# A change to a kernel

A Trainium2 kernel in Tile. Each change is traced through the code before it is run; then its result is given, and at the end why.

## The inputs

From the reference program:

~~~python
D_MODEL = 1024
BATCH = 1
SEQ = 512
DEPTH = 2
CHUNK = 64
N_MEM = 256
D_FF = 2816
NORM_EPS = 1e-6
RWKV_HEADS = 8
RWKV_HEAD_DIM = 64
RWKV_WIDTH = RWKV_HEADS * RWKV_HEAD_DIM
DECAY_LORA = 64
AAA_LORA = 64
MV_LORA = 32
GATE_LORA = 128
RWKV_LN_EPS = 64e-5
GLA_HEADS = 4
GLA_DK = 64
GLA_DV = 128
GLA_KW = GLA_HEADS * GLA_DK
GLA_VW = GLA_HEADS * GLA_DV
GLA_GATE_LORA = 16
GLA_TAU = 16.0
CONV_WIDTH = 4
XA_HEADS = 4
XA_HEAD_DIM = 128
XA_WIDTH = XA_HEADS * XA_HEAD_DIM
N_BRANCH = 3
BRANCH_WIDTH = 512
RWKV_COLS = 3 * RWKV_WIDTH + DECAY_LORA + AAA_LORA + GATE_LORA
GLA_QKV_COLS = 2 * GLA_KW + GLA_VW
GLA_COLS = GLA_QKV_COLS + GLA_GATE_LORA + GLA_VW
GATE_COLS = N_BRANCH * D_MODEL
W_IN_COLS = RWKV_COLS + GLA_COLS + XA_WIDTH + GATE_COLS
kernel_name = 'hybrid_rwkv7_gla_memattn_macaron'
~~~

The reference program's inputs, by name, type and shape:

~~~text
x: float32 [1, 512, 1024]
mem: float32 [1, 256, 1024]
ffn1_norm: float32 [2, 1024]
ffn1_w_in: float32 [2, 1024, 5632]
ffn1_w_out: float32 [2, 2816, 1024]
mix_norm: float32 [2, 1024]
mem_norm: float32 [2, 1024]
w_in: float32 [2, 1024, 6928]
rwkv_mu: float32 [2, 1792]
rwkv_w0: float32 [2, 512]
rwkv_w2: float32 [2, 64, 512]
rwkv_a0: float32 [2, 512]
rwkv_a2: float32 [2, 64, 512]
rwkv_g2: float32 [2, 128, 512]
rwkv_k_k: float32 [2, 512]
rwkv_k_a: float32 [2, 512]
rwkv_r_k: float32 [2, 8, 64]
rwkv_ln_w: float32 [2, 512]
rwkv_ln_b: float32 [2, 512]
rwkv_v0: float32 [1, 512]
rwkv_v1: float32 [1, 512, 32]
rwkv_v2: float32 [1, 32, 512]
gla_conv: float32 [2, 4, 1024]
gla_a_up: float32 [2, 16, 256]
gla_a_bias: float32 [2, 256]
gla_norm: float32 [2, 512]
xa_w_kv: float32 [2, 1024, 1024]
w_branch: float32 [2, 3, 512, 1024]
w_out: float32 [2, 1024, 1024]
ffn2_norm: float32 [2, 1024]
ffn2_w_in: float32 [2, 1024, 5632]
ffn2_w_out: float32 [2, 2816, 1024]
final_norm: float32 [1024]
~~~

## The kernel

This version passes the check below. Parts that the changes do not touch are left out, as marked.

~~~python
import math
from contextlib import ExitStack
import numpy as np
import concourse.bacc as bacc
import concourse.bass as bass
import concourse.tile as tile
from concourse import mybir
from concourse.bass_utils import run_bass_kernel_spmd
F32 = mybir.dt.float32
F32R = mybir.dt.float32r
I32 = mybir.dt.int32
AF = mybir.ActivationFunctionType
ALU = mybir.AluOpType
AX = mybir.AxisListType
PSUM = bass.MemoryType.PSUM
P = 128
T = 512
D = 1024
KD = 8
L = 2
NMEM = 256
NFB = 11
H = 256
# ... lines 24 to 29 left out
COLS = {}
_n = 0
for _name, _w in (("ffn1_norm", 8), ("mix_norm", 8), ("mem_norm", 8), ("ffn2_norm", 8), ("mu", 14), ("w0", 4),
                  ("a0", 4), ("k_k", 4), ("k_a", 4), ("r_k", 4), ("ln_w", 4), ("ln_b", 4), ("v0", 4), ("conv", 32),
                  ("a_bias", 2), ("gla_norm", 4), ("final_norm", 8)):
    COLS[_name] = _n
    _n += _w
NPAR = _n
CONST = {}
# ... lines 39 to 45 stand in the diff
NRW = CONST["reset"][0]
def constants():
    c = np.zeros((P, NCONST), np.float32)
    def put(name, a):
        o, w = CONST[name]
        c[:, o:o + w] = a
    i = np.arange(P)[:, None]
    j = np.arange(P)[None, :]
    same = (i // 64) == (j // 64)
# ... lines 55 to 61 stand in the diff
    for q in range(2):
        for e in range(2):
            st = np.where(((i < 64) == (e == 1)) & (q == 1), s ^ 60, s)
            ma.append(st < (t ^ 60 if q else t))
            mr.append(st <= t)
# ... lines 67 to 72 stand in the diff
    for b in (4, 8, 16, 32):
        put(f"lev{b}", (j // (2 * b) == i // (2 * b)) & (j // b != i // b))
    put("reset", (np.arange(512)[None, :] % 64) != 0)
    return c
class Tile:
    def __init__(self, pool, shape, dt, name, tag, bufs):
        self.pool, self.shape, self.dt, self.name, self.tag, self.bufs = pool, shape, dt, name, tag, bufs
        self.real, self.users, self.writes, self.reads, self.runs = None, [], [], [], ([], [])
        self.before, self.gone, self.free = (), None, False
# ... lines 82 to 85 left out
def regroup(pattern, shape, sizes):
    def parse(side):
        groups, inside = [], None
        for w in side.replace("(", " ( ").replace(")", " ) ").split():
            if w == "(":
                inside = []
            elif w == ")":
                groups.append(inside)
                inside = None
            elif inside is None:
                groups.append([w])
            else:
                inside.append(w)
# ... lines 99 to 109 left out
class View:
    def __init__(self, tile, dt, steps, rows, at):
        self.tile, self.dt, self.steps, self.rows, self.at = tile, dt, steps, rows, at
        self.flat = tile.pool.space is not None and tile.pool.space == bass.MemoryType.DRAM
    def step(self, name, args, kw, **new):
        a = dict(dt=self.dt, rows=self.rows, at=self.at)
        a.update(new)
        return View(self.tile, a["dt"], self.steps + ((name, args, kw),), a["rows"], a["at"])
    def __getitem__(self, key):
        if not isinstance(key, tuple):
            key = (key,)
        if self.flat:
            return self.step("__getitem__", (key if len(key) > 1 else key[0],), {}, at=self.at[key])
        r = range(*self.rows)[key[0]]
        return self.step("__getitem__", (key,), {}, rows=(r.start, r.stop), at=self.at[key[1:]])
    def rearrange(self, pattern, **sizes):
        shape = (self.at.shape if self.flat else (self.rows[1] - self.rows[0], *self.at.shape))
        apart, order, out = regroup(pattern, shape, sizes)
        if not self.flat:
            apart, order, out = apart[1:], [o - 1 for o in order[1:]], out[1:]
        return self.step("rearrange", (pattern,), sizes, at=self.at.reshape(apart).transpose(order).reshape(out))
    def unsqueeze(self, d):
        return self.step("unsqueeze", (d,), {}, at=np.expand_dims(self.at, d - 1))
    def to_broadcast(self, shape):
        return self.step("to_broadcast", (shape,), {}, at=np.broadcast_to(self.at, shape[1:]))
    def lattice(self, offset, dims):
        at = offset + sum(np.arange(n).reshape([-1] + [1] * (len(dims) - 1 - i)) * s for i, (s, n) in enumerate(dims))
        assert not self.steps and at.min() >= 0 and at.max() < self.at.size
        return self.step("lattice", (offset, dims), {}, at=at)
# ... lines 139 to 150 left out
    def n(self):
        return self.at.size
# ... lines 153 to 155 left out
    def area(self):
        lo, hi = int(self.at.min()), int(self.at.max()) + 1
        mask = None
        if hi - lo > self.at.size:
            mask = np.zeros(hi, bool)
            mask[self.at.reshape(-1)] = True
        return self.rows[0], self.rows[1], lo, hi, mask
def overlap(a, b):
# ... lines 164 to 168 left out
    m = np.ones(hi - lo, bool)
# ... lines 170 to 173 left out
class Pool:
    def __init__(self, rec, name, bufs, space, ctx):
        self.rec, self.name, self.bufs, self.space, self.tags, self.tiles = rec, name, bufs, space, {}, []
        self.real, self.before, self.under = None, list(rec.closed), list(rec.open)
        rec.open.append(self)
        if ctx is not None:
            ctx.callback(self.close)
    def tile(self, shape, dt, name, tag, bufs=None, free=False):
        bufs = bufs or self.bufs
        t = Tile(self, shape, dt, name, tag, bufs)
        t.free = free
        ring = self.tags.setdefault(tag, [])
        t.before = [self.rec.gone(ring[-bufs])] if len(ring) >= bufs and not free else list(self.before)
        if free:
            own = self.tags.setdefault((tag, self.rec.part), [])
            if len(own) >= bufs:
                t.before.append(self.rec.gone(own[-bufs]))
            own.append(t)
        ring.append(t)
        self.tiles.append(t)
        at = np.arange(math.prod(shape[1:])).reshape(shape[1:])
        if self.space == bass.MemoryType.DRAM:
            return View(t, dt, (), (0, 1), np.arange(math.prod(shape)).reshape(shape))
        return View(t, dt, (), (0, shape[0]), at)
    def enter(self):
        if self.real is None:
# ... lines 200 to 204 left out
            self.rec.entered.append(self)
        return self.real
    def close(self):
        self.rec.open.remove(self)
        op = self.rec.op(None, "close", None, [self.rec.gone(t) for t in self.tiles] +
                         [c for c in self.rec.closed if self in c.pool.under])
        op.pool = self
        self.rec.closed.append(op)
class Op:
    def __init__(self, n, engine, what, call, deps):
        self.n, self.engine, self.what, self.call = n, engine, what, call
        self.deps, self.kind, self.pool, self.tile = deps, 1, None, None
        self.busy = self.took = self.start = 0.0
        self.mode = self.table = self.takes = self.pipe = None
# ... lines 219 to 223 left out
class Recorder:
    ENGINES = ("tensor", "vector", "scalar", "gpsimd", "sync")
    def __init__(self, tc):
        self.tc, self.ops, self.open, self.closed, self.entered, self.kind = tc, [], [], [], [], 0
        self.part, self.loose, self.tiles = None, False, 1
        for e in self.ENGINES:
            setattr(self, e, Engine(self, e))
    def op(self, engine, what, call, deps):
        o = Op(len(self.ops), engine, what, call, dict.fromkeys(deps))
        o.kind, o.loose = self.kind, self.loose
        self.ops.append(o)
# ... lines 235 to 240 left out
    def add(self, engine, what, a, k):
# ... lines 242 to 250 left out
        for v, writes in [(v, False) for v in ins] + [(v, True) for v in outs]:
            t, area = v.tile, v.area()
            if t.free and not t.users:
# ... lines 254 to 265 left out
            else:
# ... lines 267 to 273 left out
                (t.writes if writes else t.reads).append((o, area))
            if not t.users or t.users[-1] is not o:
                t.users.append(o)
# ... lines 277 to 279 left out
    def cost(self, o, ins, outs, a, k):
        out = outs[0] if outs else None
        col = any(v.n == 1 and not v.flat for v in ins[1:])
        psum = any(v.psum for v in ins)
        if o.engine == "tensor":
            n = out.n
            wide = ins[0].n > 64
            if o.what == "transpose":
                o.busy, o.took = 109, 275
            elif ins[0].dt == F32R:
                o.busy = n / 2.4 + 13.7
                o.took = n / 2.4 + 177
# ... lines 292 to 298 stand in the diff
            o.mode = (o.what != "transpose" and ins[0].dt == F32R, up(ins[0].rows[1] - ins[0].rows[0]), up(ins[0].n))
        elif o.engine == "vector":
            n = max(v.n for v in ins + outs)
            if o.what == "reciprocal":
                o.took = 130 + 6.3 * n
            elif o.what == "tensor_tensor_scan":
                o.took = 139 + 2.11 * n
            elif o.what == "memset":
# ... lines 307 to 310 left out
            o.busy = max(o.took - 80, 60)
        elif o.engine == "scalar":
            n = out.n
            o.took = 0.83 * n + (166 if psum else 207) + (90 if col else 0) + (95 if "accum_out" in k else 0)
            o.busy = o.took - 90 + (100 if "accum_out" in k else 0)
            o.table = {AF.Tanh: "exp", AF.Exp: "exp", AF.Sqrt: "sqrt", AF.Ln: "ln", AF.Silu: "silu",
                       AF.Sigmoid: "sig"}.get(a[2])
        elif o.engine == "gpsimd" and o.what == "dma_start":
            o.pipe = 4 * out.n * P / 190
            o.busy, o.took = 1000, o.pipe + 2950
        elif o.engine == "gpsimd":
            o.took = 95 + 0.84 * out.n
            o.busy = o.took
        else:
# ... lines 325 to 327 left out
            o.busy, o.took = max(440, o.pipe), o.pipe + 1450
# ... lines 329 to 339 left out
    def choose(self, ready, last, est, t):
        small = [q for q in ready if q[0] == 0]
        big = min((q for q in ready if q[0]), default=None)
        if not small:
            return big
        same = [q for q in small if q[-1].mode == last]
        if same:
            return min(same)
        if big is None or (last is not None and not last[0]):
            return min(small)
        first = min(small)
        if sum(q[-1].busy for q in small) >= 400 or t - min(est[q[-1]] for q in small) >= self.HOLD:
            return first
        return big
    def run(self, late):
        import heapq
        todo = {o: len(o.deps) for o in self.ops}
        ready, free = {e: [] for e in self.ENGINES}, dict.fromkeys(self.ENGINES, 0.0)
        wait = dict.fromkeys(self.ENGINES, None)
# ... lines 359 to 363 left out
        def slot(o):
# ... lines 365 to 371 left out
            held.setdefault(k, []).append(o)
            return False
        def put(t, what, o):
            nonlocal count
            count += 1
            heapq.heappush(events, (t, count, what, o))
        def free_up(o):
            for q in o.next:
# ... lines 380 to 383 left out
                if todo[q] == 0:
                    put(est[q], "ready", q)
        for o in self.ops:
            if not todo[o]:
                put(0.0, "ready", o)
        while events:
            t, _, what, o = heapq.heappop(events)
            touched = set()
            while True:
                if what == "ready":
                    if o.engine is None:
                        o.start = t
                        order.append(o)
                        free_up(o)
                        if o.tile is not None and o.tile.free:
                            k = o.tile.pool, o.tile.tag
                            used[k] -= 1
                            for q in held.pop(k, ()):
                                put(t + self.lag(o, q), "ready", q)
# ... lines 403 to 407 left out
                if events and events[0][0] <= t:
                    t, _, what, o = heapq.heappop(events)
                else:
                    break
            for e in touched:
                if free[e] > t:
# ... lines 414 to 432 left out
                busy = o.busy
# ... lines 434 to 436 left out
                if e == "tensor":
                    if last is not None and o.mode != last:
                        busy += 45 if o.mode[1:] == last[1:] else 92
                    last = o.mode
                if e == "scalar" and o.table is not None and o.table != table:
                    table = o.table
                    o.start += 1400
                    busy += 1400
                free[e] = t + busy
                order.append(o)
                put(free[e], "free", e)
# ... lines 448 to 450 left out
    def urgency(self, order):
        late, at = {}, 0.0
        for o in order:
            if o.engine == "tensor":
                if not o.loose:
                    late[o] = at
                at += o.busy
        for o in reversed(order):
            t = late.get(o, math.inf)
            for q in o.next:
                g = self.lag(o, q)
                took = o.took if o.pipe is None else o.pipe + (1450 if o.engine == "sync" else 2950)
                t = min(t, late[q] - (o.busy if g is None else took + g))
            late[o] = t
        for o in order:
            if late[o] == math.inf:
                late[o] = at + o.start
        return late
    def plan(self, passes=6):
# ... lines 470 to 473 left out
        for o in self.ops:
            for p in o.deps:
                p.next.append(o)
        late = {o: float(o.n) for o in self.ops}
        best = None
        for _ in range(passes):
# ... lines 480 to 484 left out
        self.end, order, self.at = best
# ... lines 486 to 498 left out
class Net:
    def __init__(self, ctx, tc, I):
        self.nc, self.I = Recorder(tc), I
# ... lines 502 to 506 left out
        self.pss = self.pool("pss", 1, space=PSUM)
        self.psy = self.pool("psy", 1, space=PSUM)
        self.dram = self.pool("dram", 1, space=bass.MemoryType.DRAM)
    def pool(self, name, bufs, ctx=None, space=None):
        return Pool(self.nc, name, bufs, space, ctx)
    def c(self, name):
        o, w = CONST[name]
        if o < P:
            return self.cst[:, o:o + w]
        return self.rwc[:, o - P:o - P + w] if o < NRW else self.mxc[:, o - NRW:o - NRW + w]
    def pcol(self, name, i):
        o = COLS[name] + i
        return self.par[:, o:o + 1]
    def hcol(self, name, i):
        o = (16 if name == "v0" else COLS[name] - COLS["w0"]) + i
        return self.half[:, o:o + 1]
    def big(self):
        return self.psb.tile([P, T], F32, name="ps_b", tag="b")
    def small(self, tag="f"):
        return self.pss.tile([P, T], F32, name="ps_" + tag, tag=tag, bufs=2 if tag == "i" else 1, free=tag != "i")
    def setup(self):
        nc, I = self.nc, self.I
        self.pars = [self.const.tile([P, NPAR], F32, name=f"par{l}", tag=f"par{l}") for l in range(L)]
        self.par = self.pars[0]
        nc.sync.dma_start(out=self.par, in_=I["par"][0])
        first = I["ffn1_in"][0][0, 0]
# ... lines 533 to 535 left out
        for k in range(KD):
            nc.sync.dma_start(out=self.x[k], in_=I["x"][k * P:(k + 1) * P, :])
        self.cst = self.const.tile([P, P], F32, name="cst", tag="cst")
        nc.sync.dma_start(out=self.cst, in_=I["cst"][:, :P])
        for l in range(1, L):
            nc.sync.dma_start(out=self.pars[l], in_=I["par"][l])
# ... lines 542 to 544 left out
        self.one = self.const.tile([P, 1], F32, name="one", tag="one")
        nc.vector.memset(self.one, 1.0)
        self.sums = {}
# ... lines 548 to 551 left out
    def layer_params(self, pool):
        nc, I, l = self.nc, self.I, self.l
        if l == 0:
            self.mem_norm(pool)
        self.omu = self.const.tile([P, 14], F32, name="omu", tag="omu")
        nc.vector.tensor_scalar(self.omu, self.par[:, COLS["mu"]:COLS["mu"] + 14], -1.0, 1.0, ALU.mult, ALU.add)
        self.half = self.const.tile([P, 20], F32, name="half", tag="half")
        for o, name, n in ((0, "w0", 16), (16, "v0", 4)):
# ... lines 560 to 574 stand in the diff
            nc.sync.dma_start(out=self.v1, in_=I["v1"][l - 1].rearrange("p (k c) -> p k c", k=4))
            self.v2 = self.stacked_weights(self.mx, "v2", I["v2"][l - 1], T)
        self.g2 = self.mx.tile([P, T], F32, name="g2", tag="g2")
        nc.sync.dma_start(out=self.g2, in_=I["g2"][l])
    def weight(self, src, kt, cols):
        nc = self.nc
        parts = []
        load, step = min(kt, 2 * T // cols), max(1, T // cols)
        for l0 in range(0, kt, load):
            nl = min(load, kt - l0)
            raw = self.load(src, l0 * cols, (l0 + nl) * cols)
            for k0 in range(0, nl, step):
# ... lines 587 to 590 left out
                nc.scalar.activation(hi, r, AF.Copy)
                nc.vector.tensor_tensor(lo, r, hi.bitcast(F32), ALU.subtract)
                for q in range(n):
                    parts.append((hi[:, q * cols:(q + 1) * cols], lo[:, q * cols:(q + 1) * cols]))
# ... lines 595 to 605 left out
        nc.tensor.matmul(ps, a[0], b[0], start=start, stop=False)
        nc.tensor.matmul(ps, a[0], b[1], start=False, stop=False)
        nc.tensor.matmul(ps, a[1], b[0], start=False, stop=stop)
        nc.kind = 0
    def split(self, hi, lo, src, scale=None):
        nc = self.nc
        if scale is None:
            nc.scalar.activation(hi, src, AF.Copy)
            nc.vector.tensor_tensor(lo, src, hi.bitcast(F32), ALU.subtract)
        else:
            nc.scalar.activation(hi, src, AF.Copy, scale=scale)
            nc.vector.scalar_tensor_tensor(lo, src, scale, hi.bitcast(F32), ALU.mult, ALU.subtract)
    def total(self, ps, name, hi, lo, src):
        nc = self.nc
        nc.scalar.activation(hi, src, AF.Copy)
        nc.vector.tensor_tensor(lo, src, hi.bitcast(F32), ALU.subtract)
        for i, a in enumerate((hi, lo)):
            nc.tensor.matmul(ps, self.sums[name], a, start=i == 0, stop=i == 1)
    def norm_in(self, name, pool):
# ... lines 625 to 628 left out
        rs, _ = self.rstd(self.x, T, D, pool)
        return [(hi[:, k, :], lo[:, k, :]) for k in range(KD)], rs
    def norm_mix(self, pool):
# ... lines 632 to 634 left out
        rs, _ = self.rstd(self.x, T, D, pool, copy=False)
# ... lines 636 to 640 left out
    def sumsq(self, xs, n, pool):
        nc = self.nc
        tag, bufs = ("fm", 2) if pool.name == "ffn" else ("sqa", 1)
        acc = pool.tile([P, n], F32, name="sqa", tag=tag, bufs=bufs)
        for k, x in enumerate(xs):
# ... lines 646 to 652 left out
    def rstd(self, xs, n, dim, pool, copy=True):
# ... lines 654 to 657 left out
        ps = self.small()
# ... lines 659 to 663 left out
        ps = self.small()
        for t in range(nt):
            nc.tensor.matmul(ps[:, t * P:(t + 1) * P], rt[:, t:t + 1].to_broadcast([P, P]), self.c("ident"),
# ... lines 667 to 673 left out
    def half_sums(self, pool, xs, norm):
        nc = self.nc
        sums = [[self.keep.tile([P, 2, 4, H], F32R, name="n12", tag=t) for t in ("yh", "yl")],
                [self.keep.tile([P, 1, 4, H], F32R, name="t3", tag=t) for t in ("kT", "vm")],
                [pool.tile([P, 1, 4, H], F32R, name="t4", tag=t, bufs=1) for t in ("t4h", "t4l")]]
        for q in range(4):
            h = pool.tile([P, 4, H], F32, name="fh", tag="fq", bufs=2)
            t = pool.tile([P, 4, H], F32, name="ts", tag="ts", bufs=2)
            for i in range(2):
                nc.scalar.activation(h[:, 2 * i:2 * i + 2, :], self.x[q + 4 * i].rearrange("p (a t) -> p a t", a=2),
                                     AF.Copy, scale=self.pcol(norm, q + 4 * i))
# ... lines 685 to 689 left out
            for (hi, lo), c0, n in zip(sums, (0, 2, 3), (2, 1, 1)):
                nc.scalar.activation(hi[:, :, q, :], t[:, c0:c0 + n, :], AF.Copy)
                nc.vector.tensor_tensor(lo[:, :, q, :], t[:, c0:c0 + n, :], hi[:, :, q, :].bitcast(F32), ALU.subtract)
        ops = {"b11": [(a[:, :H], b[:, :H]) for a, b in xs[:4]]}
        ops["b21"] = [(a[:, :H], b[:, :H]) for a, b in xs[4:]]
        ops["b22"] = [(a[:, H:], b[:, H:]) for a, b in xs[4:]]
        for n, i, j in (("n1", 0, 0), ("n2", 0, 1), ("t3", 1, 0), ("t4", 2, 0)):
            hi, lo = sums[i]
            ops[n] = [(hi[:, j, q, :], lo[:, j, q, :]) for q in range(4)]
        return ops
    def piece(self, pool, r):
# ... lines 701 to 703 left out
        self.nc.scalar.activation(hi, r, AF.Copy)
        self.nc.vector.tensor_tensor(lo, r, hi.bitcast(F32), ALU.subtract)
        return [(hi[:, q * P:(q + 1) * P], lo[:, q * P:(q + 1) * P]) for q in range(4)]
    def part(self, ps, w, xs, first):
        nc = self.nc
        nc.kind = 1
        for q in range(4):
            for i, (a, b) in enumerate(((0, 0), (0, 1), (1, 0))):
                nc.tensor.matmul(ps, w[q][a], xs[q][b], start=first and q == 0 and i == 0, stop=q == 3 and i == 2,
                                 skip_group_check=True)
        nc.kind = 0
    def ffn(self, w_in, w_out, norm, aside=None, last=False):
        nc, l = self.nc, self.l
        with ExitStack() as ctx:
# ... lines 718 to 721 left out
            for b in range(2):
                mhi = pool.tile([P, NFB, T], F32R, name="mhi", tag="mhi", bufs=1)
                mlo = pool.tile([P, NFB, T], F32R, name="mlo", tag="mlo", bufs=1)
                def whole(j):
                    src = w_in[b, j]
                    pp = self.big(), self.small("i")
                    for c0, half in (((0, 3), 0), ((2, 1), 4)):
# ... lines 729 to 780 left out
                js = list(range(NFB))
# ... lines 782 to 803 left out
    def product(self, w, xs, ps=None):
        ps = self.big() if ps is None else ps
# ... lines 806 to 812 left out
        ps = self.proj(i)
# ... lines 814 to 830 left out
            ps = self.psy.tile([P, T], F32, name="ps_y", tag="y", free=True)
# ... lines 832 to 872 left out
        two = lambda name, *w: [self.rw.tile([P, *w], F32, name=f"{name}{i}", tag=f"{name}{i}") for i in range(2)]
        self.abd = two("abd", 2, P)
        self.qs, self.S = two("qs", P), two("S", P)
# ... lines 876 to 878 left out
    def t256(self, name, bufs=1):
        return self.rw.tile([P, 256], F32, name=name, tag=name, bufs=bufs)
    def rwkv_gates(self, hp, hf, wz, r, k, v):
        nc, t1 = self.nc, self.t256
        nc.part = "gates"
        N = 256
# ... lines 885 to 906 left out
        nc.vector.tensor_tensor_scan(G, self.c("reset")[:, :N], sg, 0.0, ALU.mult, ALU.add)
# ... lines 908 to 917 left out
    def rwkv_first(self, hp, hf, r, k, v, kk, kh, a, G):
        nc, rw, t1 = self.nc, self.rw, self.t256
        nc.part = "first"
        N = 256
        ch = lambda a: a.rearrange("p (c t) -> p c t", c=4)
        E = rw.tile([P, 4, 65], F32, name="E", tag="E", bufs=2)
# ... lines 924 to 957 left out
        pss = [self.small("i") for _ in range(2)]
        nc.tiles = 2
        for c in range(4):
            for j in range(2):
                js = slice(j * 64, j * 64 + 64)
                nc.tensor.matmul(pss[j][:, c * P:(c + 1) * P], KBc[js, c, :], AR[js, c, :], start=True, stop=True)
        nc.tiles = 1
# ... lines 965 to 976 left out
        halves = ((slice(64, 128), MAp[64:128, :, :, 0, :]), (slice(0, 64), MAp[0:64, :, :, 1, :]))
# ... lines 978 to 986 left out
        ps = self.small("i")
        nc.tiles = 2
# ... lines 989 to 993 left out
        nc.tiles = 1
# ... lines 995 to 1008 left out
        ps = self.small("i")
# ... lines 1010 to 1013 left out
        ps = self.small("i")[:, :N]
# ... lines 1015 to 1043 left out
    def rwkv_second(self, hp, hf, E, AR, VU, u0, GR, Z, KBT, bv):
        nc, rw, t1 = self.nc, self.rw, self.t256
        nc.part = "second"
        N = 256
        cs = slice(hf * N, (hf + 1) * N)
        y = t1("y", 2)
        for c in range(4):
            g = hf * 4 + c
            p, par = c // 2, c % 2
# ... lines 1053 to 1060 left out
                psq = self.psy.tile([P, T], F32, name="ps_y", tag="y", free=True)
# ... lines 1062 to 1068 left out
            if g < 7:
                pst = self.small("f")
                nc.tensor.matmul(pst[:, :P], KBT[:, c, :], VU[:, c, :], start=True, stop=True)
                for j in range(2):
                    js = slice(j * 64, j * 64 + 64)
# ... lines 1074 to 1078 left out
        psy = self.psy.tile([P, T], F32, name="ps_y", tag="y", free=True)[:, :N]
        nc.tiles = 2
# ... lines 1081 to 1086 left out
        nc.tiles = 1
        nc.vector.tensor_tensor(y, psy, y, ALU.add)
        return y, bv
    def rwkv_out(self, hp, hf, y, bv):
        nc, rw, t1 = self.nc, self.rw, self.t256
        nc.part = "out"
        N = 256
# ... lines 1094 to 1107 left out
        for _ in range(3):
# ... lines 1109 to 1112 left out
        ps = self.small("f")
# ... lines 1114 to 1127 left out
    def rwkv_fill(self, rkv, fill):
        todo, made, done = list(fill), 0, None
        share = [0, 2, 2, 2, 2, 2, 2, 2, 2]
        for n in range(9):
# ... lines 1132 to 1141 left out
            for _ in range(share[n]):
# ... lines 1143 to 1146 left out
    def xa_proj(self, pool, mh, ml):
        nc, I = self.nc, self.I
        mh, ml = (a.rearrange("p a b -> p (a b)").rearrange("p (k m) -> p k m", k=KD) for a in (mh, ml))
        for k in range(KD):
            mt = self.nrm.tile([P, NMEM], F32, name="mt", tag="sq", bufs=2)
            nc.sync.dma_start(out=mt, in_=I["mem"][k * P:(k + 1) * P, :])
            self.split(mh[:, k, :], ml[:, k, :], mt, self.pcol("mem_norm", k))
        kT = pool.tile([P, 4, NMEM], F32, name="kT", tag="kT", bufs=1)
        for j in range(4):
            w = self.weight(I["w_k"][self.l, j], KD, P)
# ... lines 1157 to 1161 left out
        ps = [self.big() for _ in range(2)]
        for q in range(4):
            w = self.weight(I["w_v"][self.l, q], 2, T)
            for kk in range(2):
                k = 2 * q + kk
                for t in range(2):
                    ts = slice(t * P, (t + 1) * P)
                    self.mm3(ps[t], (mh[:, k, ts], ml[:, k, ts]), w[kk], k == 0, k == KD - 1)
        for t in range(2):
            nc.scalar.activation(vm[:, t, :], ps[t], AF.Copy, scale=self.rsmt[:, t:t + 1])
        return kT, vm
    def xa_query(self, pool, j):
        ps = self.proj(XQ + j)
        q = pool.tile([P, T], F32, name="xq", tag="xq", bufs=2)
        self.nc.scalar.activation(q, ps, AF.Copy)
        return q
    def xa_head(self, pool, j, q, kT, vm):
# ... lines 1179 to 1181 left out
        for hh in range(2):
            ps = self.small()
# ... lines 1184 to 1186 left out
            mx = pool.tile([P, 4], F32, name="mx", tag="mx", bufs=1)
            nc.vector.reduce_max(mx[:, 0:2], ps.rearrange("p (a b) -> p a b", a=2), AX.X)
            nc.vector.tensor_scalar(mx[:, 0:2], mx[:, 0:2], -sc, None, ALU.mult)
            pr = pool.tile([P, 2, NMEM], F32, name="pr", tag="pr", bufs=1)
            for t in range(2):
                nc.scalar.activation(pr[:, t, :], ps[:, t * NMEM:(t + 1) * NMEM], AF.Exp, scale=sc, bias=mx[:, t:t + 1],
                                     accum_out=mx[:, 2 + t:3 + t])
            nc.vector.reciprocal(mx[:, 2:4], mx[:, 2:4])
            for t in range(2):
                nc.vector.tensor_scalar(pr[:, t, :], pr[:, t, :], mx[:, 2 + t:3 + t], None, ALU.mult)
            ps = self.small()
# ... lines 1198 to 1202 left out
            nc.scalar.activation(pt, ps.rearrange("p (m t) -> p m t", m=2), AF.Copy)
            ps = self.small()[:, :256]
            for m in range(2):
                nc.tensor.matmul(ps, vm[:, m, j * P:(j + 1) * P], pt[:, m, :], start=m == 0, stop=m == 1)
            nc.scalar.activation(q[:, hh * 256:(hh + 1) * 256], ps, AF.Copy)
        nc.sync.dma_start(out=self.yx[j], in_=q)
    def gla_conv(self, pool, i, out):
        nc = self.nc
        nc.part = "gla"
        ps = self.proj(GQKV + i)
        a = pool.tile([P, T], F32, name="gc", tag="gc", bufs=2)
        nc.scalar.activation(a, ps, AF.Copy, scale=self.pcol("conv", 24 + i))
# ... lines 1215 to 1218 left out
    def gla_al(self, pool):
        nc = self.nc
        nc.part = "gla"
        raw = self.load(self.I["w_al"][self.l], 0, KD * 16).rearrange("p (k c) -> p k c", k=KD)
        w = self.wp.tile([P, KD, 32], F32R, name="whi", tag="whi", bufs=3)
        nc.scalar.activation(w[:, :, 0:16], raw, AF.Copy)
        nc.vector.tensor_tensor(w[:, :, 16:32], raw, w[:, :, 0:16].bitcast(F32), ALU.subtract)
        ps = self.big()
        nc.kind = 1
        for k, (hi, lo) in enumerate(self.h):
            nc.tensor.matmul(ps[0:32, :], w[:, k, :], hi, start=k == 0, stop=k == KD - 1, skip_group_check=True)
            nc.tensor.matmul(ps[0:16, :], w[:, k, 0:16], lo, start=False, stop=k == KD - 1, skip_group_check=True)
        nc.kind = 0
        return self.stacked(pool, "al", ps[0:32, :])
    def stacked(self, pool, name, src):
        nc = self.nc
        r = pool.tile([96, T], F32R, name=name, tag=name, bufs=1)
        nc.scalar.activation(r[0:32, :], src, AF.Copy)
        nc.vector.tensor_tensor(r[32:64, :], src, r[0:32, :].bitcast(F32), ALU.subtract)
        nc.scalar.activation(r[64:96, :], src, AF.Copy)
        return r
    def stacked_weights(self, pool, name, src, n):
        nc = self.nc
        raw = self.gp.tile([96, n], F32, name=name + "_f", tag=name + "_f", bufs=1)
        nc.sync.dma_start(out=raw, in_=src)
        r = pool.tile([96, n], F32R, name=name, tag=name, bufs=1)
        nc.scalar.activation(r, raw, AF.Copy)
        nc.vector.tensor_tensor(r[64:96, :], raw[64:96, :], r[64:96, :].bitcast(F32), ALU.subtract)
        return r
    def gla_decay(self, pool, hp, al):
        nc = self.nc
        nc.part = "gla"
        ps = self.small()
        nc.tensor.matmul(ps, self.aup[:, hp * P:(hp + 1) * P], al, start=True, stop=True)
        z = pool.tile([P, T], F32, name="gz", tag="gz", bufs=1)
        nc.scalar.activation(z, ps, AF.Identity, bias=self.pcol("a_bias", hp))
# ... lines 1255 to 1260 left out
        nc.vector.tensor_tensor_scan(f, self.c("reset"), z, 0.0, ALU.mult, ALU.add)
        nc.scalar.activation(e, f, AF.Exp, scale=1.0 / 16)
        nc.scalar.activation(f, f, AF.Exp, scale=-1.0 / 16)
        return e, f
    def gla_pair(self, pool, hp, al, yh, yl, between):
        nc = self.nc
        nc.part = "gla"
        t = lambda name, bufs=1: pool.tile([P, T], F32, name=name, tag=name, bufs=bufs)
        E, F = self.gla_decay(pool, hp, al)
        between()
        nc.part = "gla"
# ... lines 1272 to 1282 stand in the diff
        kh = t("gq")
        Ec = E.rearrange("p (c t) -> p c t", c=8)
        nc.vector.tensor_tensor(kh.rearrange("p (c t) -> p c t", c=8), kg.rearrange("p (c t) -> p c t", c=8),
                                Ec[:, :, 63:64].to_broadcast([P, 8, 64]), ALU.mult)
        ps = self.small("i")
        for p in range(4):
# ... lines 1289 to 1296 stand in the diff
            self.gla_conv(pool, 4 + 2 * hp + j, v)
            ps = self.small("i")
            for p in range(4):
                nc.tensor.transpose(ps[:, p * P:(p + 1) * P], v[:, p * P:(p + 1) * P], self.c("ident"))
# ... lines 1301 to 1326 stand in the diff
            if n == 0:
                nc.vector.tensor_copy(St[:, 0, :], src)
            else:
                nc.vector.scalar_tensor_tensor(St[:, n, :], St[:, n - 1, :], Ec[:, n, 63:64], src, ALU.mult, ALU.add)
        gate = []
        for j in range(2):
# ... lines 1333 to 1350 stand in the diff
            hi, lo = (q.tile([P, T], F32R, name=n, tag=n, bufs=1) for q, n in ((self.lr, "khi"), (pool, "glo")))
            self.total(ps, "ones", hi, lo, sq)
            sd = t("gc", 2)
            nc.scalar.activation(sd, ps, AF.Sqrt, bias=self.eps[:, 0:1], scale=1.0 / 128)
            ri = sd
            nc.vector.reciprocal(ri, sd)
            nc.vector.scalar_tensor_tensor(o, o, self.pcol("gla_norm", h), ri, ALU.mult, ALU.mult)
            nc.vector.tensor_tensor(o, o, gate[j], ALU.mult)
# ... lines 1359 to 1361 left out
        ps = self.proj(GATE + j * KD + m)
        nc.scalar.activation(s, ps, AF.Tanh, scale=0.5)
        return s
    def branch(self, j, m, yh, yl, first, s=None):
        nc = self.nc
        if s is None:
            s = self.gate(j, m, self.mx.tile([P, T], F32, name="gs", tag="gs", bufs=2))
        ps = self.product(self.weight(self.I["w_branch"][self.l, j, m], 4, P), [(yh[:, k, :], yl[:, k, :]) for k in range(4)])
# ... lines 1370 to 1374 left out
    def mix(self):
        nc, I, l = self.nc, self.I, self.l
        with ExitStack() as octx:
            self.mx = self.pool("mx", 1, octx)
# ... lines 1379 to 1393 left out
                        nc.sync.dma_start(out=y, in_=src[q])
                    self.split(yh[:, q, :], yl[:, q, :], y)
                return yh, yl
            with ExitStack() as ctx:
                self.lr = self.pool("lr", 1, ctx)
                xp = self.pool("xa", 1, ctx)
                def head(j):
                    self.xa_head(xp, j, self.xa_query(xp, j), kT, vm)
# ... lines 1402 to 1410 stand in the diff
                    self.gla_pair(gp, 1, al, yh, yl, self.rwkv_lora)
                    rkv = self.rwkv_rkv(0)
                self.rw = self.pool("rw", 1, ctx)
                self.rwkv_zeros()
                two = []
                def second_branch(m):
                    if m == 0:
                        two.extend(restore(self.yx))
# ... lines 1419 to 1426 left out
                eg += [self.mx.tile([P, T], F32, name="early", tag=f"eg{i}", bufs=1) for i in range(2)]
                gates = [self.gate(0, m, g) for m, g in enumerate(eg)]
                yh, yl = restore(self.yd, self.y3)
            self.mg = self.pool("mg", 1, octx)
            mhi = self.mg.tile([P, KD, T], F32R, name="mghi", tag="mghi")
            mlo = self.mg.tile([P, KD, T], F32R, name="mglo", tag="mglo")
# ... lines 1433 to 1435 left out
            for m in range(KD):
                old = self.nrm.tile([P, T], F32, name="xold", tag="sq", bufs=2)
                nc.sync.dma_start(out=old, in_=self.xd[m])
                w = self.weight(I["w_out"][l, m], KD, P)
# ... lines 1440 to 1443 left out
    def mem_norm(self, pool):
        nc, I = self.nc, self.I
        mt = [pool.tile([P, 4, NMEM], F32, name="m", tag="fq", bufs=2) for _ in range(2)]
        mt = [t[:, k, :] for t in mt for k in range(4)]
        for k in range(KD):
            nc.sync.dma_start(out=mt[k], in_=I["mem"][k * P:(k + 1) * P, :])
# ... lines 1450 to 1454 left out
    def finish(self, out):
# ... lines 1456 to 1463 left out
        ps = self.small()
        for i, a in enumerate((acc, sq)):
            for t in range(4):
                nc.tensor.matmul(ps[:, t:t + 1], a[:, t * P:(t + 1) * P], self.one, start=i == t == 0,
                                 stop=i == 1 and t == 3, skip_group_check=True)
        nc.scalar.activation(rt, ps[:, 0:4], AF.Sqrt, bias=self.eps[:, 0:1], scale=1.0 / D)
        nc.vector.reciprocal(rt, rt)
        ps = self.small()
        for t in range(4):
            nc.tensor.matmul(ps[:, t * P:(t + 1) * P], rt[:, t:t + 1].to_broadcast([P, P]), self.c("ident"),
# ... lines 1474 to 1477 left out
    def run(self, out):
        self.setup()
        for l in range(L):
            self.par = self.pars[l]
            self.l = l
            self.ffn(self.I["ffn1_in"][l], self.I["ffn1_out"][l], "ffn1_norm", self.layer_params)
            self.mix()
            self.ffn(self.I["ffn2_in"][l], self.I["ffn2_out"][l], "ffn2_norm", last=l == L - 1)
        self.finish(out)
def pack(a):
    f = lambda v: np.ascontiguousarray(v, dtype=np.float32)
    ch = lambda v: v.reshape(-1, P).T
    r = {"x": f(a["x"][0].T), "mem": f(a["mem"][0].T), "cst": constants()}
    for n in ("ffn1", "ffn2"):
        v = a[n + "_w_in"].reshape(L, 2, 4, P, 2, 2, NFB, P).transpose(0, 5, 6, 3, 4, 1, 2, 7)
        r[n + "_in"] = f(np.stack([v[:, :, :, :, h, k] for h, k in ((0, 0), (1, 1), (0, 1), (1, 0))], axis=4)
# ... lines 1494 to 1498 left out
    main = np.concatenate([w[..., :al], w[..., al + 16:]], axis=2)
# ... lines 1500 to 1506 left out
    wz = np.zeros((L, 4, 2, 64, 2, P), np.float32)
    for i, n in enumerate(("rwkv_w2", "rwkv_a2")):
# ... lines 1509 to 1511 left out
    r["aup"] = f(np.concatenate([a["gla_a_up"]] * 6, axis=1))
    r["v1"] = f(a["rwkv_v1"].reshape(L - 1, 4, P, 32).transpose(0, 2, 1, 3).reshape(L - 1, P, 128))
    r["v2"] = f(np.concatenate([a["rwkv_v2"]] * 3, axis=1))
    par = np.zeros((L, P, NPAR), np.float32)
    for l in range(L):
        def put(name, v):
            v = ch(np.asarray(v, np.float32).reshape(-1))
            par[l][:, COLS[name]:COLS[name] + v.shape[1]] = v
        for n in ("ffn1_norm", "mix_norm", "mem_norm", "ffn2_norm", "gla_norm"):
            put(n, a[n][l])
        for n in ("mu", "w0", "a0", "k_k", "k_a", "r_k", "ln_w", "ln_b"):
            put(n, a["rwkv_" + n][l])
        if l > 0:
            put("v0", a["rwkv_v0"][l - 1])
        put("conv", a["gla_conv"][l])
        put("a_bias", a["gla_a_bias"][l])
        put("final_norm", a["final_norm"])
    r["par"] = par
    return r
def build(shapes):
    nc = bacc.Bacc("TRN2", target_bir_lowering=False, num_devices=1)
    ins = {n: nc.dram_tensor(f"in_{n}_dram", s, F32, kind="ExternalInput").ap() for n, s in shapes.items()}
# ... lines 1534 to 1540 left out
def kernel(**arrays):
    packed = pack({n: np.asarray(v) for n, v in arrays.items()})
# ... lines 1543 to 1546 left out
    return np.ascontiguousarray(res.results[0]["out_0_dram"].T).reshape(1, T, D)
~~~

## The check

Each version is built for the chip and then run in the instruction-level simulator with its race detector on. The run must end, and the outputs must be finite and agree with the reference within bounds. A version can fail by a data race, a semaphore race, a deadlock, NaN or inf, wrong values, a read of memory that it has not written, or a refusal by the build. The simulator fills memory that was never written with NaN and refuses most reads of bytes that still belong to an earlier tile. Tile gives a tile its slot at its first write; tiles of one tag take their slots in the order in which the code first writes them, while other ready work may be reordered; a deadlock over slots is found when the kernel is built. The race detector takes semaphore waits and drains, with what follows from them, as order. Queue order serves between TensorE's matmuls and transposes, except in the row-tile case below; on another engine it does not order a compute instruction's write after an earlier compute instruction's read, whatever the distance. It also counts as data races, when nothing orders them, two engines on one PSUM bank and 32-partition quadrant, reads included; two matmuls from different row tiles of one tiling mode into one bank and quadrant; and two Pool instructions in which different Q7 cores both read or both write the same 16 partitions, the cores being counted from each operand's start partition. A wait on an engine's compute instruction covers its earlier compute instructions. Most reads of SBUF or PSUM bytes last written under another tensor's name are refused, padding included.

## Change 1, to the kernel above

~~~diff
--- before.py
+++ after.py
@@ -39,7 +39,7 @@
 _n = 0
 for _name, _w in (("ident", 128), ("ma", 256), ("mr", 256),
                   ("eye", 64), ("in4", 64), ("up1", 128), ("up2", 128), ("lev4", 128),
-                  ("lev8", 128), ("lev16", 128), ("lev32", 128), ("reset", 512), ("mgla", 256), ("ones", 128), ("blk", 128)):
+                  ("lev8", 128), ("lev16", 128), ("lev32", 128), ("reset", 512), ("mgla", 128), ("ones", 128), ("blk", 128)):
     CONST[_name] = (_n, _w)
     _n += _w
 NCONST = _n
@@ -55,7 +55,6 @@
     put("ident", i == j)
     put("ones", 1.0)
     put("blk", same)
-    put("mgla", np.concatenate([same & (i <= j), same & (i > j)], axis=1))
     s = i % 64
     t = np.arange(64)[None, :]
     ma, mr = [], []
@@ -67,6 +66,7 @@
     put("ma", np.concatenate(ma, axis=1))
     put("mr", np.concatenate(mr, axis=1))
     put("eye", s == t)
+    put("mgla", np.concatenate([s <= t, s > t], axis=1))
     put("in4", s // 4 == t // 4)
     put("up1", (j % 4 == 0) & (i == j + 1))
     put("up2", (j % 4 < 2) & (i == 4 * (j // 4) + 2))
@@ -292,7 +292,7 @@
             else:
                 o.busy = 2 * max(108 if wide else 58, 2 * n / 2.4 + 2.7)
                 if self.tiles > 1:
-                    o.busy = 2 * (2 * n / 2.4 + 2.7)
+                    o.busy = 2 * max(108 if wide and n <= 64 else 54, 2 * n / 2.4 + 2.7)
                 o.took = o.busy / 2 + 2 * n / 2.4 + 168
                 o.busy /= self.tiles
             up = lambda q: 32 if q <= 32 else 64 if q <= 64 else 128
@@ -560,15 +560,15 @@
             nc.vector.tensor_scalar(self.half[:, o:o + n], self.par[:, COLS[name]:COLS[name] + n], 0.5, None, ALU.mult)
     def mix_params(self):
         nc, I, l = self.nc, self.I, self.l
-        self.mxc = self.mx.tile([P, NCONST - 512 - NRW], F32, name="mxc", tag="mxc")
-        nc.sync.dma_start(out=self.mxc, in_=I["cst"][:, NRW:NCONST - 512])
-        c = self.gp.tile([P, 512], F32, name="mgla", tag="mgla")
-        nc.sync.dma_start(out=c, in_=I["cst"][:, NCONST - 512:])
-        self.mgla = c[:, 0:256]
+        self.mxc = self.mx.tile([P, NCONST - 384 - NRW], F32, name="mxc", tag="mxc")
+        nc.sync.dma_start(out=self.mxc, in_=I["cst"][:, NRW:NCONST - 384])
+        c = self.gp.tile([P, 384], F32, name="mgla", tag="mgla")
+        nc.sync.dma_start(out=c, in_=I["cst"][:, NCONST - 384:])
+        self.mgla = c[:, 0:P]
         self.sums["ones"] = self.gp.tile([P, P], F32R, name="ones_r", tag="ones_r")
-        nc.scalar.activation(self.sums["ones"], c[:, 256:384], AF.Copy)
+        nc.scalar.activation(self.sums["ones"], c[:, 128:256], AF.Copy)
         self.sums["blk"] = self.mx.tile([P, P], F32R, name="blk_r", tag="blk_r")
-        nc.scalar.activation(self.sums["blk"], c[:, 384:], AF.Copy)
+        nc.scalar.activation(self.sums["blk"], c[:, 256:], AF.Copy)
         self.aup = self.stacked_weights(self.gp, "aup", I["aup"][l], 256)
         if l > 0:
             self.v1 = self.gp.tile([P, 4, 32], F32, name="v1", tag="v1")
@@ -1272,11 +1272,8 @@
         q, k = t("gq"), t("gk", 2)
         self.gla_conv(pool, hp, q)
         self.gla_conv(pool, 2 + hp, k)
-        qz = self.qz
-        qr, kg, kr = t("qr"), t("kg"), t("kr")
-        for j in range(2):
-            js = slice(j * 64, j * 64 + 64)
-            nc.vector.scalar_tensor_tensor(qz[j][js, :], q[js, :], 0.125, E[js, :], ALU.mult, ALU.mult)
+        qe, qr, kg, kr = t("qe"), t("qr"), t("kg"), t("kr")
+        nc.vector.scalar_tensor_tensor(qe, q, 0.125, E, ALU.mult, ALU.mult)
         nc.vector.scalar_tensor_tensor(qr, q, 0.125, F, ALU.mult, ALU.mult)
         nc.vector.tensor_tensor(kg, k, F, ALU.mult)
         nc.vector.tensor_tensor(kr, k, E, ALU.mult)
@@ -1289,8 +1286,26 @@
             nc.tensor.transpose(ps[:, p * P:(p + 1) * P], kh[:, p * P:(p + 1) * P], self.c("ident"))
         KT = pool.tile([P, 4, P], F32, name="KT", tag="KT", bufs=1)
         nc.scalar.activation(KT, ps.rearrange("p (a b) -> p a b", a=4), AF.Copy)
-        mg = self.mgla
+        halves = [slice(j * 64, j * 64 + 64) for j in range(2)]
         VT, GT = [], []
+        pss = [self.small("i") for _ in range(2)]
+        nc.tiles = 4
+        for p in range(4):
+            for i, (a, b) in enumerate(((kg, qe), (kr, qr))):
+                for par, ts in enumerate(halves):
+                    tk = slice((2 * p + par) * 64, (2 * p + par + 1) * 64)
+                    for j, js in enumerate(halves):
+                        nc.tensor.matmul(pss[j][ts, (4 * i + p) * 64:(4 * i + p + 1) * 64], a[js, tk], b[js, tk],
+                                         start=True, stop=True)
+        nc.tiles = 1
+        for j in range(2):
+            pf = pool.tile([P, 2, 4, 64], F32, name="pf", tag="pf", bufs=1)
+            nc.vector.tensor_tensor(pf, pss[j].rearrange("p (i a t) -> p i a t", i=2, a=4),
+                                    self.mgla.rearrange("p (i t) -> p i t", i=2).unsqueeze(2).to_broadcast([P, 2, 4, 64]),
+                                    ALU.mult)
+            gt = pool.tile([P, 4, 64], F32, name="GT", tag="GT", bufs=2)
+            nc.vector.tensor_tensor(gt, pf[:, 0], pf[:, 1], ALU.add)
+            GT.append(gt)
         for j in range(2):
             js = slice(j * 64, j * 64 + 64)
             v = t("gk", 2)
@@ -1301,26 +1316,15 @@
             vt = pool.tile([P, 4, P], F32, name="VT", tag="VT", bufs=2)
             nc.scalar.activation(vt, ps.rearrange("p (a b) -> p a b", a=4), AF.Copy)
             VT.append(vt)
-            gt = pool.tile([P, 4, P], F32, name="GT", tag="GT", bufs=2)
-            for half in range(2):
-                ps = self.small("i").rearrange("p (a b) -> p a b", a=4)
-                for i in range(2):
-                    tk = slice((2 * half + i) * P, (2 * half + i + 1) * P)
-                    nc.tensor.matmul(ps[:, i, :], kg[js, tk], qz[j][js, tk], start=True, stop=True)
-                    nc.tensor.matmul(ps[:, 2 + i, :], kr[js, tk], qr[js, tk], start=True, stop=True)
-                pf = [pool.tile([P, 2, P], F32, name=f"pf{i}", tag=f"pf{i}", bufs=1) for i in range(2)]
-                for i in range(2):
-                    nc.vector.tensor_tensor(pf[i], ps[:, 2 * i:2 * i + 2, :],
-                                            mg[:, i * P:(i + 1) * P].unsqueeze(1).to_broadcast([P, 2, P]), ALU.mult)
-                nc.vector.tensor_tensor(gt[:, 2 * half:2 * half + 2, :], pf[0], pf[1], ALU.add)
-            GT.append(gt)
         kv = [self.small("c"), self.small("f")]
+        nc.tiles = 4
         for p in range(4):
             for par in range(2):
                 ts = slice(par * 64, par * 64 + 64)
                 for j in range(2):
                     js = slice(j * 64, j * 64 + 64)
                     nc.tensor.matmul(kv[par][js, p * P:(p + 1) * P], KT[ts, p, js], VT[j][ts, p, :], start=True, stop=True)
+        nc.tiles = 1
         St = pool.tile([P, 7, P], F32, name="St", tag="St", bufs=1)
         for n in range(7):
             src = kv[n % 2][:, (n // 2) * P:(n // 2 + 1) * P]
@@ -1333,18 +1337,26 @@
             s = self.mx.tile([P, T], F32, name="gs", tag="gs", bufs=2)
             nc.scalar.activation(s, self.proj(GGO + 2 * hp + j), AF.Silu)
             gate.append(s)
+        yb = [self.psy.tile([P, T], F32, name="ps_y", tag="y", free=True), self.small("c")]
+        at = lambda j, n: yb[n % 2][:, (4 * j + n // 2) * 64:(4 * j + n // 2 + 1) * 64]
+        nc.tiles = 2
+        for j in range(2):
+            for n in range(8):
+                ts = halves[n % 2]
+                nc.tensor.matmul(at(j, n), VT[j][ts, n // 2, :], GT[j][ts, n // 2, :], start=True, stop=n == 0,
+                                 skip_group_check=True)
+        for ns in ((1, 2), (2, 1), (3, 4), (4, 3), (5, 6), (6, 5), (7, 7)):
+            for j, n in enumerate(ns):
+                js = halves[j]
+                nc.tensor.matmul(at(j, n), St[js, n - 1, :], qe[js, n * 64:(n + 1) * 64], start=False, stop=True,
+                                 skip_group_check=True)
+        nc.tiles = 1
         for j in range(2):
             h = 2 * hp + j
-            ps = self.psy.tile([P, T], F32, name="ps_y", tag="y", free=True)
-            for p in range(4):
-                nc.tensor.matmul(ps[:, p * P:(p + 1) * P], VT[j][:, p, :], GT[j][:, p, :], start=True, stop=False)
-                for par in range(2):
-                    n = 2 * p + par
-                    if n > 0:
-                        tk = slice(n * 64, n * 64 + 64)
-                        nc.tensor.matmul(ps[:, tk], St[:, n - 1, :], qz[j][:, tk], start=False, stop=par == 1)
             o = pool.tile([P, T], F32, name="go", tag="go", bufs=1)
-            nc.scalar.activation(o, ps, AF.Copy)
+            for par in range(2):
+                nc.scalar.activation(o.rearrange("p (a e t) -> p a e t", a=4, e=2)[:, :, par, :],
+                                     yb[par][:, j * H:(j + 1) * H].rearrange("p (a t) -> p a t", a=4), AF.Copy)
             sq = t("gc", 2)
             nc.scalar.activation(sq, o, AF.Square)
             ps = self.small("i")
@@ -1402,9 +1414,6 @@
                 with ExitStack() as c2:
                     gp = self.gp = self.pool("gla", 1, c2)
                     self.mix_params()
-                    self.qz = [gp.tile([P, T], F32, name=f"qz{i}", tag=f"qz{i}", bufs=1) for i in range(2)]
-                    nc.gpsimd.memset(self.qz[0][64:128, :], 0.0)
-                    nc.gpsimd.memset(self.qz[1][0:64, :], 0.0)
                     yh, yl = ybuf()
                     al = self.gla_al(gp)
                     self.gla_pair(gp, 0, al, yh, yl, lambda: (head(0), head(1)))
~~~

### Trace

1. The hunks, in order.
 - CONST: "mgla" width 256 to 128. It is built as `[s <= t, s > t]` over 64 columns each, and the old put is removed.
 - cost: only the planner's time estimate.
 - mix_params: the tail load is 384 columns instead of 512; `mxc` covers NRW up to NCONST-384; new slices for mgla, ones and blk.
 - gla_pair operands: `qe` (tag "qe") replaces the zero-padded `qz`.
 - Scores: two PSUM tiles of tag "i", then `pf` [P,2,4,64] and GT [P,4,64]. The old score loop is removed.
 - kv: only `nc.tiles` around it.
 - Output: `yb` is two PSUM banks (psy "y", pss "c"), matmuls in a new order, and an interleaving copy into `o`.
 - mix: the qz tiles and their Pool memsets go.

2. Do the constant columns still line up? After reset (512) come mgla 128, ones 128 and blk 128, so the tail is 384. `mxc` has NCONST-384-NRW = 512 columns, exactly reset. In `c`, 0:128 is mgla, `c[:, 128:256]` is ones and `c[:, 256:]` is blk. In `put("mgla", np.concatenate([s <= t, s > t], axis=1))`, s is [128,1] and t is [1,64], giving [128,128]. The loop above makes `st` and leaves s alone. These agree.

3. Is `qe` fully written? `nc.vector.scalar_tensor_tensor(qe, q, 0.125, E, ...)` writes all 128 partitions and 512 columns before any read. All uses of qe take rows `js`, so the zero padding is no longer needed for separating heads. No printed line still reads `qz`.

4. Score matmuls, p=0, i=0. par=0, j=0: kg[0:64, 0:64], qe[0:64, 0:64] into pss[0][0:64, 0:64]. j=1: rows 64:128 into pss[1][0:64, 0:64]. par=1: tokens 64:128 into partitions 64:128 of the same columns. Middle, p=2, i=1: columns (4+2)*64 = 384:448. Last, p=3, i=1, par=1: tokens 448:512, columns 448:512. Do two row tiles meet in one bank? Row tile j goes only to pss[j], a separate tile and thus a separate bank; par selects disjoint quadrants. Each region has a single start=True, stop=True matmul, so clearing bits of neighbours costs nothing. No collision here.

5. Mask and GT. `pss[j].rearrange("p (i a t) -> p i a t", i=2, a=4)` matches column (4i+p)*64. The mask view becomes [P,2,1,64] and is broadcast to [P,2,4,64]. VectorE has one PSUM input and one SBUF input, which is legal. Row r of GT[:, p] is key r%64 of chunk 2p + r//64, and the columns are that chunk's queries, as the old diagonal blocks held. `pf` has one buffer; its j=1 write waits for the j=0 add. GT has two buffers and two tiles per pair.

6. Slots of "i". The conversion transposes use one, pss takes two, and the VT loop's `ps = self.small("i")` follows after pss is read by the mask products, which depend on nothing later. The same ring order holds for "c": kv[0] is finished by the St chain before yb[1] takes it. No cycle appears in these lines.

7. kv: `kv[par][js, ...]` from rows `ts`. Row tile par goes only to bank kv[par], column tile j. Clean.

8. Output, first loop: `ts = halves[n % 2]`, `at(j, n)` lies in `yb[n % 2]`, all 128 partitions. n=0: rows 0:64 into bank yb[0], columns 0:64. n=1: rows 64:128 into yb[1], columns 0:64. Last, j=1, n=7: rows 64:128 into yb[1], columns 448:512. Up to here each bank sees one row tile.

9. Second loop: the row tile is `js = halves[j]`, while the bank is still n%2. First trip (1,2): j=0, n=1 reads St[0:64, 0, :] and writes yb[1]; j=1, n=2 uses rows 64:128 and writes yb[0]. Bank yb[1] was just written by row tile 64:128 (step 8) and now gets row tile 0:64. Second trip (2,1): j=0, n=2 puts row tile 0 into yb[0], where j=1, n=2 of the previous trip used row tile 64. Last trip (7,7): j=0 and j=1 both write yb[1], from two row tiles, back to back.

10. Does anything order these? The outputs span all four quadrants, so quadrants do not separate them. The mode is the same, 64 rows by 128 columns. The Trainium skill's PSUM page says different row tiles may not access one bank at the same time, that software must synchronise them, and that the collision error was measured. Queue order is excluded across row tiles by the check. The St operands bring a wait on VectorE, but that chain depends on kv, not on the VT/GT matmuls, and the (7,7) pair has nothing from another engine between its members that depends on the first. Tile gives two TensorE instructions queue order only. The recorder's omitted lines show no printed mechanism of waiting, and reordering cannot help since at(0,1) itself needs rows 64:128 then rows 0:64 in one bank. The suspicion stands.

11. Do the accumulations also survive? In the order written, every first-loop matmul has start=True. By the PSUM page each clears the written bits of its whole bank over its quadrants. After j=1, n=6 only columns 448:512 of yb[0] keep their bits. Then at(0,2), columns 64:128, is written with start=False onto clear bits: it overwrites, and the VT·GT part is lost. The removed code finished each group's additions before the next start, so this was not present before. `skip_group_check=True` hides it from the group check. This gives finite wrong values as well.

12. The copy into `o`: view (a e t) with e=par takes columns of chunk 2a+par, from yb[par][:, j*256:(j+1)*256]. The mapping is right and both banks are read by ScalarE after their writers.

13. Weighing: the build has no printed reason to refuse. During the run the detector would meet different row tiles in yb[0] and yb[1] with no order, on every schedule, since each at(j,n) with j != n%2 takes both. The wrong sums of step 11 would show only in the comparison of outputs. The forecast is a data race on the PSUM banks of `yb`, with wrong values behind it.

Verdict before the run: it fails with a data race (chance of passing: 4 in 100).

### Result

The version failed with a data race.

~~~text
PsumBankConflict: PSUM bank conflict (core 0): PE WRITE(ps_y_4868) and the earlier PE WRITE(ps_y_4868) both use PSUM bank 7, partitions 0-31, and nothing orders them: the earlier instruction is PE instruction #2722 and engine PE is only synchronized with PE instructions through #2718. PSUM collision: two Tensor Engine matmuls from different row tiles (stationary operands at SBUF partitions 0 and 64, tiling mode 64x128) write the same PSUM bank quadrant (partitions 0-127 and 0-127) without ordering. The PE array runs different row tiles of one tiling mode concurrently; on trn2 this is NRT error 1004 (PSUM_COLLISION) at 4 or more fp32 columns per matmul and silently wrong sums at 1-2 columns.
Prior Instruction I-4954 :  PE Matmult out=[dt.float32@ps_y_4868_set+448:[[512, 128], [1, 64]]] in=[dt.float32@GT_4802_set+192:[[256, 64], [1, 64]], dt.float32@VT_4918_set+384:[[512, 64], [1, 128]]] start_tensor_calc=True stop_tensor_calc=False tile_size=(64, 128) tile_position=(0, 0) 
Current Instruction I-4964 :  PE Matmult wait:S[DVE_49]>=592 out=[dt.float32@ps_y_4868_set+320:[[512, 128], [1, 64]]] in=[dt.float32@qe_4656_set+32896:[[512, 64], [1, 64]], dt.float32@St_4951_set+57472:[[896, 64], [1, 128]]] start_tensor_calc=False stop_tensor_calc=True tile_size=(64, 128) tile_position=(64, 0) 
~~~

## Why change 1 failed

Another version passed the same check. Against the failing version:

~~~diff
--- before.py
+++ after.py
@@ -1287,7 +1287,7 @@
         KT = pool.tile([P, 4, P], F32, name="KT", tag="KT", bufs=1)
         nc.scalar.activation(KT, ps.rearrange("p (a b) -> p a b", a=4), AF.Copy)
         halves = [slice(j * 64, j * 64 + 64) for j in range(2)]
-        VT, GT = [], []
+        VT, GT = [], self.GT
         pss = [self.small("i") for _ in range(2)]
         nc.tiles = 4
         for p in range(4):
@@ -1303,9 +1303,8 @@
             nc.vector.tensor_tensor(pf, pss[j].rearrange("p (i a t) -> p i a t", i=2, a=4),
                                     self.mgla.rearrange("p (i t) -> p i t", i=2).unsqueeze(2).to_broadcast([P, 2, 4, 64]),
                                     ALU.mult)
-            gt = pool.tile([P, 4, 64], F32, name="GT", tag="GT", bufs=2)
-            nc.vector.tensor_tensor(gt, pf[:, 0], pf[:, 1], ALU.add)
-            GT.append(gt)
+            for ts in halves:
+                nc.vector.tensor_tensor(GT[j][ts, :, ts], pf[ts, 0], pf[ts, 1], ALU.add)
         for j in range(2):
             js = slice(j * 64, j * 64 + 64)
             v = t("gk", 2)
@@ -1338,25 +1337,20 @@
             nc.scalar.activation(s, self.proj(GGO + 2 * hp + j), AF.Silu)
             gate.append(s)
         yb = [self.psy.tile([P, T], F32, name="ps_y", tag="y", free=True), self.small("c")]
-        at = lambda j, n: yb[n % 2][:, (4 * j + n // 2) * 64:(4 * j + n // 2 + 1) * 64]
+        for j in range(2):
+            for p in range(4):
+                nc.tensor.matmul(yb[j][:, p * P:(p + 1) * P], VT[j][:, p, :], GT[j][:, p, :], start=p == 0, stop=False,
+                                 skip_group_check=True)
         nc.tiles = 2
-        for j in range(2):
-            for n in range(8):
-                ts = halves[n % 2]
-                nc.tensor.matmul(at(j, n), VT[j][ts, n // 2, :], GT[j][ts, n // 2, :], start=True, stop=n == 0,
-                                 skip_group_check=True)
-        for ns in ((1, 2), (2, 1), (3, 4), (4, 3), (5, 6), (6, 5), (7, 7)):
-            for j, n in enumerate(ns):
-                js = halves[j]
-                nc.tensor.matmul(at(j, n), St[js, n - 1, :], qe[js, n * 64:(n + 1) * 64], start=False, stop=True,
-                                 skip_group_check=True)
+        for n in range(1, 8):
+            tk = slice(n * 64, n * 64 + 64)
+            for j, js in enumerate(halves):
+                nc.tensor.matmul(yb[j][:, tk], St[js, n - 1, :], qe[js, tk], start=False, stop=True, skip_group_check=True)
         nc.tiles = 1
         for j in range(2):
             h = 2 * hp + j
             o = pool.tile([P, T], F32, name="go", tag="go", bufs=1)
-            for par in range(2):
-                nc.scalar.activation(o.rearrange("p (a e t) -> p a e t", a=4, e=2)[:, :, par, :],
-                                     yb[par][:, j * H:(j + 1) * H].rearrange("p (a t) -> p a t", a=4), AF.Copy)
+            nc.scalar.activation(o, yb[j], AF.Copy)
             sq = t("gc", 2)
             nc.scalar.activation(sq, o, AF.Square)
             ps = self.small("i")
@@ -1414,6 +1408,9 @@
                 with ExitStack() as c2:
                     gp = self.gp = self.pool("gla", 1, c2)
                     self.mix_params()
+                    self.GT = [gp.tile([P, 4, P], F32, name=f"GT{i}", tag=f"GT{i}", bufs=1) for i in range(2)]
+                    for g in self.GT:
+                        nc.gpsimd.memset(g, 0.0)
                     yh, yl = ybuf()
                     al = self.gla_al(gp)
                     self.gla_pair(gp, 0, al, yh, yl, lambda: (head(0), head(1)))
~~~

The reported pair lies in the output matmuls. The first loop takes its row tile from `ts = halves[n % 2]`. The second takes it from `js = halves[j]`, while `at` still picks the bank by `yb[n % 2]`.

I-4954 is j=1, n=6: output column (4+3)·64 = 448, GT offset 192, VT offset 384, rows 0:64, bank yb[0]. I-4964 is j=1, n=2 of trip (1,2): output column (4+1)·64 = 320 of the same bank. Its qe offset 32896 is 64·512+128 and its St offset 57472 is 64·896+128, so it reads rows 64:128. It waits only on DVE. PE is synchronized through #2718, and the prior write is #2722.

The rule is in the message and the PSUM page: queue order does not cover different row tiles of one tiling mode in one bank and quadrant.

The repair gives each head its own bank. The GT part becomes full 128-row matmuls, which need the zeroed block-diagonal `self.GT`. The `St` matmuls then put only row tile `js` into `yb[j]`. This cures the fault.

A chip would be harmed: the page measured error 1004 at 4 or more columns, and these have 64 (not run on a chip).

The trace in hindsight. Step 9, with step 10's missing order, decided it; its first trip already holds the reported current instruction.

One statement is false. Step 13: "each at(j,n) with j != n%2 takes both". That fails for at(1,0), which has no St matmul, so seven of the eight such regions take both row tiles.

Step 10 leaned in part on left-out recorder lines; the message settles that doubt, since nothing orders the pair.

Step 11's second fault, written bits cleared by later `start=True` matmuls, follows from the PSUM page but was not run. The passing version does not have it: `start=p == 0` clears each bank once, before every addition.

To carry over. When matmuls are split into row tiles, list for each PSUM bank the stationary start partition of every matmul that writes it, across all accumulation phases. A bank chosen by one index and rows chosen by another will mix row tiles.
